# Rework of the layer-0 attention phase and the final affine: causal mask on the vector engine, modulation sums by half-width transposes, last column chunk on GpSimd

A Trainium2 kernel in raw Bass, reviewed for correctness before it was run.

## The reference

~~~python
import math
import jax, jax.numpy as jnp
from jax import lax
import numpy as np
D_MODEL = 2048
BATCH = 1
SEQ = 256
DEPTH = 2
N_MIXERS = 2
N_A_LAYERS = (DEPTH + 1) // 2
N_B_LAYERS = DEPTH // 2
DA_HEAD_DIM = 128
DA_HEADS = D_MODEL // (2 * DA_HEAD_DIM)
SW_HEAD_DIM = 64
SW_HEADS = D_MODEL // SW_HEAD_DIM
SW_KV_HEADS = SW_HEADS // 8
SW_GROUP = SW_HEADS // SW_KV_HEADS
SW_QKV_WIDTH = (SW_HEADS + 2 * SW_KV_HEADS) * SW_HEAD_DIM
WINDOW = 128
Q_BLOCK = 128
D_FF = 4 * D_MODEL
ROPE_THETA = 10000.0
LN_EPS = 1e-5
ALPHA = (2 * DEPTH) ** 0.25
BETA = (8 * DEPTH) ** -0.25
N_MOD = 6
kernel_name = "hybrid_diffattn_swa_sink_deepnorm_adaln"
def rope_tables(seq, dim):
    inv = 1.0 / (ROPE_THETA ** (jnp.arange(0, dim, 2, dtype=jnp.float32) / dim))
    ang = jnp.arange(seq, dtype=jnp.float32)[:, None] * inv[None, :]
    return jnp.cos(ang), jnp.sin(ang)
def apply_rope(x, cos, sin):
    bshape = (x.shape[1],) + (1,) * (x.ndim - 3) + (cos.shape[-1],)
    cs = cos.reshape(bshape).astype(x.dtype)
    sn = sin.reshape(bshape).astype(x.dtype)
    x1, x2 = jnp.split(x, 2, axis=-1)
    return jnp.concatenate([x1 * cs - x2 * sn, x2 * cs + x1 * sn], axis=-1)
def layer_norm(x, g, b):
    xf = x.astype(jnp.float32)
    mu = jnp.mean(xf, axis=-1, keepdims=True)
    var = jnp.mean(jnp.square(xf - mu), axis=-1, keepdims=True)
    y = (xf - mu) * lax.rsqrt(var + LN_EPS)
    return (y * g.astype(jnp.float32) + b.astype(jnp.float32)).astype(x.dtype)
def diff_attention(h, w_qkv, w_o, lq1, lk1, lq2, lk2, subln_g, layer_idx, cos, sin):
    B, S, _ = h.shape
    H, d = DA_HEADS, DA_HEAD_DIM
    q, k, v = jnp.split(h @ w_qkv, 3, axis=-1)
    q = apply_rope(q.reshape(B, S, 2 * H, d), cos, sin) * (d ** -0.5)
    k = apply_rope(k.reshape(B, S, 2 * H, d), cos, sin)
    v = v.reshape(B, S, H, 2 * d)
    lam_init = 0.8 - 0.6 * math.exp(-0.3 * layer_idx)
    f32 = jnp.float32
    lam = (jnp.exp(jnp.sum(lq1.astype(f32) * lk1.astype(f32)))
           - jnp.exp(jnp.sum(lq2.astype(f32) * lk2.astype(f32))) + lam_init)
    nb = S // Q_BLOCK
    q_blocks = q.reshape(B, nb, Q_BLOCK, 2 * H, d).transpose(1, 0, 2, 3, 4)
    kpos = jnp.arange(S)
    def block(args):
        qb, n = args
        s = jnp.einsum('bqhd,bkhd->bhqk', qb, k).astype(f32)
        qpos = n * Q_BLOCK + jnp.arange(Q_BLOCK)
        s = jnp.where(kpos[None, :] <= qpos[:, None], s, -jnp.inf)
        p = jax.nn.softmax(s, axis=-1).reshape(B, H, 2, Q_BLOCK, S)
        a = (p[:, :, 0] - lam * p[:, :, 1]).astype(v.dtype)
        return jnp.einsum('bhqk,bkhe->bqhe', a, v)
    o = lax.map(block, (q_blocks, jnp.arange(nb)))
    o = o.transpose(1, 0, 2, 3, 4).reshape(B, S, H, 2 * d)
    of = o.astype(f32)
    of = of * lax.rsqrt(jnp.mean(of * of, axis=-1, keepdims=True) + LN_EPS)
    o = (of * subln_g.astype(f32) * (1.0 - lam_init)).astype(h.dtype)
    return o.reshape(B, S, H * 2 * d) @ w_o
def sliding_window_attention(h, w_qkv, b_qkv, sinks, w_o, b_o, cos, sin):
    B, S, _ = h.shape
    H, KV, G, d = SW_HEADS, SW_KV_HEADS, SW_GROUP, SW_HEAD_DIM
    qkv = h @ w_qkv + b_qkv
    q = qkv[..., :H * d].reshape(B, S, KV, G, d)
    k = qkv[..., H * d:(H + KV) * d].reshape(B, S, KV, d)
    v = qkv[..., (H + KV) * d:].reshape(B, S, KV, d)
    q = apply_rope(q, cos, sin) * (d ** -0.5)
    k = apply_rope(k, cos, sin)
    nb = S // Q_BLOCK
    qb = q.reshape(B, nb, Q_BLOCK, KV, G, d)
    kb = k.reshape(B, nb, Q_BLOCK, KV, d)
    vb = v.reshape(B, nb, Q_BLOCK, KV, d)
    pad = ((0, 0), (1, 0), (0, 0), (0, 0), (0, 0))
    kw = jnp.concatenate([jnp.pad(kb, pad)[:, :-1], kb], axis=2)
    vw = jnp.concatenate([jnp.pad(vb, pad)[:, :-1], vb], axis=2)
    f32 = jnp.float32
    s = jnp.einsum('bnqkgd,bnjkd->bnkgqj', qb, kw).astype(f32)
    blk = jnp.arange(nb)[:, None]
    qpos = blk * Q_BLOCK + jnp.arange(Q_BLOCK)[None, :]
    kpos = blk * Q_BLOCK - Q_BLOCK + jnp.arange(2 * Q_BLOCK)[None, :]
    diff = qpos[:, :, None] - kpos[:, None, :]
    valid = (diff >= 0) & (diff < WINDOW) & (kpos[:, None, :] >= 0)
    s = jnp.where(valid[None, :, None, None], s, -jnp.inf)
    sink = sinks.astype(f32).reshape(1, 1, KV, G, 1, 1)
    m = jnp.maximum(jnp.max(s, axis=-1, keepdims=True), sink)
    e = jnp.exp(s - m)
    p = e / (jnp.sum(e, axis=-1, keepdims=True) + jnp.exp(sink - m))
    o = jnp.einsum('bnkgqj,bnjkd->bnqkgd', p.astype(v.dtype), vw)
    return o.reshape(B, S, H * d) @ w_o + b_o
def squared_relu_mlp(h, w_up, w_down):
    return jnp.square(jax.nn.relu(h @ w_up)) @ w_down
def setup_inputs(seed: int = 0) -> dict:
    key = jax.random.key(seed)
    ks = jax.random.split(key, 24)
    f32 = jnp.float32
    def nrm(k, shape, s):
        return jax.random.normal(k, shape, f32) * s
    D = D_MODEL
    return {
        "x": nrm(ks[0], (BATCH, SEQ, D), 1.0),
        "c": nrm(ks[1], (BATCH, D), 1.0),
        "w_ada": nrm(ks[2], (DEPTH, D, N_MOD * D), 0.2 * D ** -0.5),
        "b_ada": nrm(ks[3], (DEPTH, N_MOD * D), 0.02),
        "ln_mix_g": 1.0 + nrm(ks[4], (DEPTH, D), 0.02),
        "ln_mix_b": nrm(ks[5], (DEPTH, D), 0.02),
        "ln_mlp_g": 1.0 + nrm(ks[6], (DEPTH, D), 0.02),
        "ln_mlp_b": nrm(ks[7], (DEPTH, D), 0.02),
        "w_up": nrm(ks[8], (DEPTH, D, D_FF), D ** -0.5),
        "w_down": nrm(ks[9], (DEPTH, D_FF, D), BETA * D_FF ** -0.5),
        "a_w_qkv": nrm(ks[10], (N_A_LAYERS, D, 3 * D), D ** -0.5),
        "a_w_o": nrm(ks[11], (N_A_LAYERS, D, D), BETA * D ** -0.5),
        "a_lambda_q1": nrm(ks[12], (N_A_LAYERS, DA_HEAD_DIM), 0.1),
        "a_lambda_k1": nrm(ks[13], (N_A_LAYERS, DA_HEAD_DIM), 0.1),
        "a_lambda_q2": nrm(ks[14], (N_A_LAYERS, DA_HEAD_DIM), 0.1),
        "a_lambda_k2": nrm(ks[15], (N_A_LAYERS, DA_HEAD_DIM), 0.1),
        "a_subln_g": 1.0 + nrm(ks[16], (N_A_LAYERS, 2 * DA_HEAD_DIM), 0.02),
        "b_w_qkv": nrm(ks[17], (N_B_LAYERS, D, SW_QKV_WIDTH), D ** -0.5),
        "b_b_qkv": nrm(ks[18], (N_B_LAYERS, SW_QKV_WIDTH), 0.02),
        "b_sinks": nrm(ks[19], (N_B_LAYERS, SW_HEADS), 0.5),
        "b_w_o": nrm(ks[20], (N_B_LAYERS, D, D), BETA * D ** -0.5),
        "b_b_o": nrm(ks[21], (N_B_LAYERS, D), 0.02),
    }
def reference(x, c, w_ada, b_ada, ln_mix_g, ln_mix_b, ln_mlp_g, ln_mlp_b, w_up, w_down,
              a_w_qkv, a_w_o, a_lambda_q1, a_lambda_k1, a_lambda_q2, a_lambda_k2, a_subln_g,
              b_w_qkv, b_b_qkv, b_sinks, b_w_o, b_b_o):
    S = x.shape[1]
    cos_a, sin_a = rope_tables(S, DA_HEAD_DIM)
    cos_b, sin_b = rope_tables(S, SW_HEAD_DIM)
    c_act = jax.nn.silu(c)
    for i in range(DEPTH):
        mod = (c_act @ w_ada[i] + b_ada[i])[:, None, :]
        sh_a, sc_a, g_a, sh_m, sc_m, g_m = jnp.split(mod, N_MOD, axis=-1)
        h = x * (1.0 + sc_a) + sh_a
        if i % N_MIXERS == 0:
            j = i // N_MIXERS
            y = diff_attention(h, a_w_qkv[j], a_w_o[j], a_lambda_q1[j], a_lambda_k1[j],
                               a_lambda_q2[j], a_lambda_k2[j], a_subln_g[j], i, cos_a, sin_a)
        else:
            j = i // N_MIXERS
            y = sliding_window_attention(h, b_w_qkv[j], b_b_qkv[j], b_sinks[j], b_w_o[j],
                                         b_b_o[j], cos_b, sin_b)
        x = layer_norm(ALPHA * x + (1.0 + g_a) * y, ln_mix_g[i], ln_mix_b[i])
        h = x * (1.0 + sc_m) + sh_m
        y = squared_relu_mlp(h, w_up[i], w_down[i])
        x = layer_norm(ALPHA * x + (1.0 + g_m) * y, ln_mlp_g[i], ln_mlp_b[i])
    return x
_drawn_inputs = setup_inputs
def setup_inputs(seed=0):
    import zlib
    import numpy as np
    out = dict(_drawn_inputs(seed))
    spreads = {}
    factors = {'a_lambda_q2': 3.091,
     'a_lambda_k2': 3.1,
     'a_subln_g': 22.42,
     'b_b_qkv': 7.227,
     'b_sinks': 8.0,
     'b_b_o': 3.819}
    for name, (base, spread) in spreads.items():
        noise = np.random.default_rng([zlib.crc32(name.encode()), seed]).standard_normal(out[name].shape)
        drawn = base * np.exp(spread * noise) if base else spread * noise
        out[name] = __import__('jax').numpy.asarray(drawn.astype(out[name].dtype))
    for name, factor in factors.items():
        out[name] = (out[name] * factor).astype(out[name].dtype)
    return out
~~~

## The kernel before

This version passed the check below.

Parts that the change does not touch are left out, as marked.

~~~python
import math
from contextlib import ExitStack
import numpy as np
import concourse.bass as bass
from concourse import mybir
F32 = mybir.dt.float32
F32R = mybir.dt.float32r
BF16 = mybir.dt.bfloat16
ALU = mybir.AluOpType
ACT = mybir.ActivationFunctionType
AX_X = mybir.AxisListType.X
ds = bass.ds
P = 128
D = 2048
S = 256
NT = S // P
DEPTH = 2
KT = D // P
NC = 512
NCH = D // NC
SUB = 8
SPLITS = 6
Q = 4
RAW = 5
DFF = 4 * D
QUARTERS = DFF // D
HA, DHA = 8, 128
HB, DHB, KVB = 32, 64, 4
THETA = 10000.0
EPS = 1e-5
ALPHA = (2 * DEPTH) ** 0.25
LAM_INIT = 0.8 - 0.6 * math.exp(-0.3 * 0)
SCALE_A = DHA ** -0.5
SCALE_B = DHB ** -0.5
ADA_W = 1024
ADA_SLOTS = 4
PRE = 4 * KT
PRE_SLOTS = 12
PE_PIECES = [2, 6, 10] + [KT * j + n for j in (1, 2, 3) for n in (4, 6)]
BY_PE = len(PE_PIECES)
# ... lines 41 to 44 left out
MASKED = -1e30
T0_FIRST = 2
T0_B = T0_FIRST + 16 + 4 * QUARTERS
CHUNKS = [(0, 0), (0, 1), (1, 0), (1, 1), (0, 2), (1, 2), (0, 3), (1, 3)]
HALF = 4
TAIL = 2
FIRST_ADA = [6, 7]
MOD = {(0, "a"): 0, (0, "m"): 2, (1, "a"): 4, (1, "m"): 6}
MLP_BLOCKS = 28
MLP_ADA = {1: [5], 2: [1, 5], 4: [1, 3, 5, 7], 5: [0, 1, 3, 5, 7], 6: [0, 1, 3, 5, 6, 7], 7: [0, 1, 3, 4, 5, 6, 7]}
ADA_A = {0: [], 2: [4, 5], 4: [1, 3, 5, 7], 5: [0, 1, 2, 5, 6], 6: [0, 1, 2, 4, 6, 7], 7: [0, 1, 2, 4, 5, 6, 7],
         8: [0, 1, 2, 3, 4, 5, 6, 7]}
PIECES_A = [0, 2, 7, 7, 8, 8, 8, 7, 7, 7, 6, 7, 8, 7, 5, 2]
UNITS_A = 2 * HA
S_BASE = (UNITS_A, 0)
LEAD = (-4, -1, 2, 5)
FIRST_LEAD = (1, 4, 7, 10)
UNIT_AT = {24 * (u // 4 + 1) + (FIRST_LEAD if u < 4 else LEAD)[u % 4]: u for u in range(UNITS_A)}
PAIRED = [(0, 0), (0, 1), (1, 0), (1, 1), (0, 2), (1, 2), (0, 3), (1, 3)]
PAIRED_SUB = [(j, n) for j in range(2) for n in range(4)] + [(0, 4), (0, 5), (1, 4), (1, 5), (0, 6), (1, 6), (0, 7), (1, 7)]
PAIRED_RAW = [(0, 0), (0, 1), (1, 0), (1, 1), (2, 0), (3, 0), (2, 1), (3, 1)]
PAIRED_SECOND = (13, 54)
# ... lines 67 to 74 left out
UNITS_B = HB
UNIT_AT_B = {8 * (50 + i) + 3 + k: 8 * i + k for i in range(NCH) for k in range(8)}
MLP_HALVES = (12, 2)
MLP_GATE = (8, 0)
READY = 6
# ... lines 80 to 101 left out
def trunk(nc, x_in, c_in, w_ada, b_ada, ln_mix_g, ln_mix_b, ln_mlp_g, ln_mlp_b, w_up, w_down,
          a_w_qkv, a_w_o, a_lambda_q1, a_lambda_k1, a_lambda_q2, a_lambda_k2, a_subln_g,
          b_w_qkv, b_b_qkv, b_sinks, b_w_o, b_b_o, ident_in, mask_in, rope_a_in, rope_b_in, out):
    with ExitStack() as ctx:
# ... lines 106 to 111 left out
        def sem(name):
            return ctx.enter_context(nc.semaphore(name))
# ... lines 114 to 154 left out
        R, RR, SQ = work[:, 0], work[:, 1], work[:, 2]
# ... lines 156 to 176 left out
        pair = ctx.enter_context(nc.psum_tensor("pair", [P, 2, NT, NC], F32))
        turn = ctx.enter_context(nc.psum_tensor("turn", [P, 2, 2 * NC], F32))
# ... lines 179 to 188 left out
        T = [turn[:, 0].rearrange("p (k s) -> p k s", s=S), turn[:, 1].rearrange("p (k s) -> p k s", s=S)]
# ... lines 190 to 219 left out
        bc_arrived = [sem("bc_arrived0"), sem("bc_arrived1")]
        bc_free = [sem("bc_free0"), sem("bc_free1")]
        step = sem("step")
        pstep = sem("pstep")
        loads = sem("loads")
        cleared = sem("cleared")
        vec_in = sem("vec_in")
        silu_e = sem("silu_e")
        lam_in = sem("lam_in")
        silu_ready = sem("silu_ready")
        x_loaded = [sem(f"x_loaded{i}") for i in range(NCH)]
        x_affine = sem("x_affine")
        stored = sem("stored")
        slots = {}
        for name in ("s0", "s1", "a0", "a1", "pv", "ot"):
            slots[name] = (sem(name + "_full"), sem(name + "_free"))
        nb_ready = sem("nb_ready")
        a_ready = sem("a_ready")
        et_ready = sem("et_ready")
        ssq_ready = sem("ssq_ready")
        orstd_ready = sem("orstd_ready")
        oh_ready = sem("oh_ready")
        den_ready = sem("den_ready")
        y_clear = sem("y_clear")
        kz_ready = sem("kz_ready")
# ... lines 245 to 253 left out
        def wait(eng, s, value):
            if not (isinstance(value, int) and value <= 0):
                eng.wait_ge(s, value)
        def span(start, n):
            return slice(start, start + n)
        def w_rows(w, row, col):
            return w[span(row, 4 * P), span(col, NC)].rearrange("(k p) n -> p k n", p=P)
        def ada_src(layer, part, half, kt):
            col = part * D + half * ADA_W
            return w_ada[layer, kt * P:(kt + 1) * P, span(col, ADA_W)]
        block = ctx.enter_context(nc.Block())
        @block.sync
        def _(sp):
            st = State()
            def load_ada(src):
                a = st.ada
                if a.n >= PRE + ADA_SLOTS:
                    sp.wait_ge(ada_added, a.at(1))
                sp.dma_start(ada_w[:, a.n % ADA_SLOTS], src).then_inc(ada_arrived[a.n % ADA_SLOTS], 16)
                a.n += 1
            def load_pre(n):
                a = st.ada
                for a.n in range(a.n, a.n + n):
                    old = a.n - PRE_SLOTS
                    if old in PE_PIECES:
                        sp.wait_ge(piece_taken, pe_pieces(old) + 1)
                    elif old >= 0:
                        sp.wait_ge(ada_added, ADA_SLOTS + BY_PE + old + 1 - pe_pieces(old))
                    i, kt = a.n // KT, a.n % KT
                    src = w_ada[0, span(kt * P, P), 0:2 * D].rearrange("p (a n) -> p a n", a=2)[:, :, span(i * NC, NC)]
# ... lines 284 to 286 left out
            def load_raw(quarter, src):
                if quarter >= RAW:
                    sp.wait_ge(used, raw_used(quarter - RAW))
                slot = quarter % RAW
                sp.dma_start(raw[:, slot], src).then_inc(raw_arrived[slot], 16)
            def load_half(v, q):
                load_raw(Q * v + q, w_rows(a_w_qkv[0], (2 * v + q // 2) * 4 * P, q % 2 * D))
            def load_block(src, ada=(), ada_of=None):
                b = st.block
                for q in range(Q):
# ... lines 297 to 300 left out
                b.n += 1
            def half_stream(layer, part, half):
                k = iter(range(KT))
                return lambda: ada_src(layer, part, half, next(k))
# ... lines 305 to 335 left out
            load_pre(3)
            sp.dma_start(mask32[:], mask_in).then_inc(loads, 16)
            sp.dma_start(rope_a[:], rope_a_in.rearrange("(t p) c f -> p t c f", p=P)).then_inc(loads, 16)
            sp.dma_start(rope_b[:], rope_b_in.rearrange("(t p) c f -> p t c f", p=P)).then_inc(loads, 16)
            load_pre(10)
            load_half(1, 2)
# ... lines 342 to 356 left out
            for j in range(2, NCH):
                load_block(lambda q: w_rows(a_w_o[0], q * 4 * P, j * NC), ADA_A[PIECES_A[12 + j]], of_a)
            def mlp(layer):
                def up(f, j):
                    col = f * D + j * NC
# ... lines 362 to 372 left out
                    load_block(src, mlp_pieces(b, 2 * len(parts)), of)
            mlp(0)
            for j in (4, 0, 1, 2, 3):
                load_block(lambda q: w_rows(b_w_qkv[0], q * 4 * P, j * NC))
            for i in range(2):
                load_block(paired(b_w_o[0], i))
            for j in range(2, NCH):
                load_block(lambda q: w_rows(b_w_o[0], q * 4 * P, j * NC))
            mlp(1)
            out_v = out.rearrange("o (t p) d -> p (o t) d", p=P)
            for i in range(NT * NCH):
                t, j = i // NCH, i % NCH
                sp.wait_ge(x_affine, 3 * NCH + i + 1)
                sp.dma_start(out_v[:, t, j * NC:(j + 1) * NC], x[:, t, j * NC:(j + 1) * NC]).then_inc(stored, 16)
            sp.wait_ge(stored, 16 * NT * NCH)
        @block.scalar
        def _(act):
            st = State()
            def split_hi(n):
                b = st.block
                slot, k = raw_place(b.n, n)
                act.wait_ge(raw_arrived[slot], 16 * ((Q * b.n + raw_order(b.n)[n][0]) // RAW + 1))
                act.wait_ge(used, b.at(0, SUB) + n + 1)
                act.activation(w_hi[:, (b.n * SUB + n) % SPLITS], raw[:, slot, k:k + 2],
                               ACT.Copy).then_inc(hi_ready, 1)
# ... lines 398 to 412 left out
            def up_relu(b, pp):
                block_done(b)
                wait(act, t_full[0], st.t0.at())
                act.activation(R, pair[:, pp], ACT.Relu).then_inc(evacuated, 1)
            def up_square(j):
                def run():
                    act.wait_ge(t_full[0], st.t0.at(1))
                    wait(act, f_ready, st.up.at())
                    act.activation(SQ.rearrange("p t n -> p (t n)"), turn[:, 0], ACT.Square)
# ... lines 422 to 425 left out
            def turned_half(dst, t, scale):
                def run():
                    act.wait_ge(t_full[0], st.t0.at(1))
                    act.activation(dst[:, :, t * P:(t + 1) * P], T_a, ACT.Copy, scale=scale).then_inc(t_free[0], 1)
                    st.t0.n += 1
                return run
            def turned_pair(dst, b, t, scale):
                def run():
                    act.wait_ge(t_full[0], st.t0.at(1))
                    act.activation(dst[:, :, t * P:(t + 1) * P],
                                   pair[:, (b + 1) % 2, t].rearrange("p (k s) -> p k s", s=P), ACT.Copy,
# ... lines 437 to 439 left out
            def k_turned(t):
                def run():
                    wait(act, y_clear, 2)
                    act.wait_ge(t_full[0], st.t0.at(1))
                    src = pair[:, 0, t].rearrange("p (k s) -> p k s", s=P)
                    for a in range(2):
# ... lines 446 to 683 left out
        def _(dve):
# ... lines 685 to 695 left out
            def pre_tile():
# ... lines 697 to 704 left out
                else:
                    dve.wait_ge(ada_added, ADA_SLOTS + BY_PE + n - pe_pieces(n))
                    ins = dve.scalar_tensor_tensor(dst, src, cvec[:, n % KT:n % KT + 1], dst, ALU.mult, ALU.add)
                ins.then_inc(ada_added, 1)
            def ada_tile():
                a = st.ada
                kt, half = a.n % KT, (a.n // KT) % 2
                src = ada_w[:, a.n % ADA_SLOTS]
                dve.wait_ge(ada_arrived[a.n % ADA_SLOTS], a.at(1 - PRE // ADA_SLOTS, 16, over=ADA_SLOTS))
                if kt == 0:
                    ins = dve.tensor_scalar(acc[:, half], src, cvec[:, 0:1], None, ALU.mult)
                else:
                    dve.wait_ge(ada_added, a.at(ADA_SLOTS))
                    ins = dve.scalar_tensor_tensor(acc[:, half], src, cvec[:, kt:kt + 1],
                                                   acc[:, half], ALU.mult, ALU.add)
                ins.then_inc(ada_added, 1)
                a.n += 1
            def pre_out(j):
                at = slice(4 * j, 4 * j + 4)
                to, bias = (v[:, 0:2 * KT].rearrange("p (a k) -> p a k", a=2)[:, :, at] for v in (mod, bvec))
                dve.wait_ge(t_full[1], st.t1.at(1))
                dve.tensor_tensor(to, turn[:, 1, span(j % 2 * NC, 8)].rearrange("p (a k) -> p a k", a=2), bias,
                                  ALU.add).then_inc(t_free[1], 1)
                st.t1.n += 1
                dve.wait_ge(t_free[1], st.t1.at())
                link(dve.tensor_scalar(s1[:, at], mod[:, KT + 4 * j:KT + 4 * j + 4], 1.0, None, ALU.add))
            def mod_out(layer, part, slot, half, at=1):
                def run():
                    dve.wait_ge(t_full[1], st.t1.at(1))
                    dve.tensor_tensor(mod[:, span(slot * KT + half * 8, 8)], turn[:, at, 0:8],
                                      bvec[:, span(layer * 6 * KT + part * KT + half * 8, 8)],
                                      ALU.add).then_inc(t_free[1], 1)
                    st.t1.n += 1
                return run
            def mod_turned(layer, part, slot, half):
                def run():
                    at = mod[:, span(slot * KT + half * 8, 8)]
                    dve.wait_ge(t_full[1], st.t1.at(1))
                    link(dve.tensor_reduce(at, turn[:, 1].rearrange("p (k s) -> p k s", s=P), AX_X, ALU.add))
                    dve.tensor_tensor(at, at, bvec[:, span(layer * 6 * KT + part * KT + half * 8, 8)],
                                      ALU.add).then_inc(t_free[1], 1)
                    st.t1.n += 1
                return run
            def gate_part(half, k):
                def run():
                    if k == 0:
                        bc_wait(half, 1)
                    dve.wait_ge(t_full[1], st.t1.at(1))
                    dve.scalar_tensor_tensor(gate[:, half * ADA_W + k * NC:half * ADA_W + (k + 1) * NC],
                                             turn[:, 0, 0:NC], 1.0, bc[:, half, k], ALU.add,
                                             ALU.add).then_inc(t_free[1], 1)
                    st.t1.n += 1
                    if k == 1:
                        dve.wait_ge(t_free[1], st.t1.at())
                        dve.sem_inc(bc_free[half], 1)
                return run
            def gate_out(half, slot=None):
                def run():
                    sl = half if slot is None else slot
                    bc_wait(sl, 1)
                    dve.wait_ge(t_full[1], st.t1.at(1))
                    dve.scalar_tensor_tensor(gate[:, half * ADA_W:(half + 1) * ADA_W], turn[:, 1], 1.0,
                                             bc[:, sl].rearrange("p a n -> p (a n)"),
                                             ALU.add, ALU.add).then_inc(t_free[1], 1)
                    st.t1.n += 1
                    dve.wait_ge(t_free[1], st.t1.at())
                    dve.sem_inc(bc_free[sl], 1)
                return run
            def bc_wait(slot, rows):
                st.bc_units[slot] += 16 * rows
                dve.wait_ge(bc_arrived[slot], st.bc_units[slot])
            def block_done(b):
                dve.wait_ge(used, (b + 1) * SUB + SPLITS)
            def block_(before=None, later=None, n0=0, n1=SUB, ada=(), hooks=None, beside=None, at=2):
                for n in range(n0, n1):
                    split_lo(n)
# ... lines 781 to 797 left out
            def up_lo(i):
                def run():
                    dve.wait_ge(t_free[0], st.t0.at(1))
                    dve.tensor_tensor(f_lo[:, 4 * i:4 * i + 4], chunk(SQ), f_hi[:, 4 * i:4 * i + 4].bitcast(F32),
                                      ALU.subtract).then_inc(f_ready, 1)
# ... lines 803 to 857 left out
            J = NCH - 1
# ... lines 859 to 999 left out
            def affine(site, j):
                def run():
                    bc_wait(j % 2, 2)
                    link(dve.tensor_tensor(cols(x, j), cols(x, j), over_t(bc[:, j % 2, 0]), ALU.mult))
                    dve.tensor_tensor(cols(x, j), cols(x, j), over_t(bc[:, j % 2, 1]), ALU.add).then_inc(x_affine, 1)
                    st.affine += 1
                    dve.wait_ge(x_affine, st.affine)
                    dve.sem_inc(bc_free[j % 2], 1)
                return run
            def affine_last(t, j):
                at = (slice(None), t, slice(j * NC, (j + 1) * NC))
                dve.wait_ge(last_arrived, 16 * 8)
                dve.wait_ge(xn_ready, 8 * 3 + 4 * t + j + 1)
                link(dve.tensor_tensor(x[at], x[at], ada_w[:, j, 0:NC], ALU.mult))
                dve.tensor_tensor(x[at], x[at], ada_w[:, j, NC:2 * NC], ALU.add).then_inc(x_affine, 1)
            dve.sem_inc(lo_ready, SUB)
            dve.sem_inc(ada_added, ADA_SLOTS + BY_PE)
# ... lines 1017 to 1024 left out
            def lambda_dots():
# ... lines 1026 to 1028 left out
                link(dve.tensor_tensor(prod, quad[:, :, 0], quad[:, :, 1], ALU.mult))
                dve.tensor_reduce(lam[:, 0:2], prod, AX_X, ALU.add).then_inc(lam_in, 1)
            def constants():
                dve.wait_ge(loads, 16 * 3)
# ... lines 1033 to 1059 left out
            lambda_dots()
            tiles(8)
            first_chunk(2, 0)
            tiles(8)
            lambdas()
            constants()
            tiles(8)
            first_chunk(3, 4, ada=FIRST_ADA, hooks={7: lambda: rope_qk(0, 0, SUB + 6)})
            def attend(m):
                def row_max(u):
                    nk = (u % 2 + 1) * P
                    dve.wait_ge(slots["s0"][0], u + 1)
                    dve.tensor_reduce(small[:, u % 2, 1, 0:2], scores_a.rearrange("p (h k) -> p h k", h=2)[:, :, 0:nk],
                                      AX_X, ALU.max, negate=True).then_inc(nb_ready, 1)
                def combine(u):
                    nk = (u % 2 + 1) * P
                    sm = small[:, u % 2]
                    dve.wait_ge(slots["s0"][1], u + 1)
                    wait(dve, slots["a0"][0], u)
                    wait(dve, orstd_ready, u - 1)
                    dve.scalar_tensor_tensor(sm[:, 3, 0:1], sm[:, 2, 0:1], EPS, sm[:, 2, 0:1], ALU.mult, ALU.mult)
                    link(dve.reciprocal(sm[:, 5, 1:2], sm[:, 2, 1:2]))
                    link(dve.scalar_tensor_tensor(sm[:, 6, 0:1], sm[:, 2, 0:1], lam[:, 4:5], sm[:, 5, 1:2],
                                                  ALU.mult, ALU.mult))
                    dve.scalar_tensor_tensor(a_a[:, 0:nk], p_a[:, 1, 0:nk], sm[:, 6, 0:1], p_a[:, 0, 0:nk],
# ... lines 1085 to 1088 left out
                    for e in range(2):
                        at = (slice(None), 2 * j + e, slice(qt * P, (qt + 1) * P))
                        ins = dve.scalar_tensor_tensor(f_lo[at], turned_a[:, e * P:(e + 1) * P], gsub[:, e:e + 1],
                                                       f_hi[at].bitcast(F32), ALU.mult, ALU.subtract)
                    ins.then_inc(h_ready, 1)
                if m - 11 in UNIT_AT:
                    lo(UNIT_AT[m - 11])
                if m - 5 in UNIT_AT:
                    combine(UNIT_AT[m - 5])
                if m - 4 in UNIT_AT:
                    row_max(UNIT_AT[m - 4])
            sums = {4: {5: gate_part(0, 0)}, 5: {0: gate_part(0, 1)}, 6: {5: gate_part(1, 0)}, 7: {0: gate_part(1, 1)},
                    9: {6: mod_out(0, 3, 2, 0, at=0)}, 11: {6: mod_out(0, 3, 2, 1, at=0)},
                    13: {6: mod_out(0, 4, 3, 0, at=0)}}
            for i in range(2, 14):
                block_(before=rope_qk if i % 3 and i < 12 else None, at=5 if i == 2 else 3, ada=ADA_A[PIECES_A[i]],
                       hooks=sums.get(i), beside=attend)
            st.t0.n += 16
            st.h += UNITS_A
            block_(ada=ADA_A[PIECES_A[14]], beside=attend,
                   hooks={1: lambda: out_a(0, SUB * 14 - 1)(12, 0), 3: lambda: out_a(1)(13, 1)})
            block_(before=out_a(2), ada=ADA_A[PIECES_A[15]], hooks={5: known_a, 6: mod_out(0, 4, 3, 1, at=0)})
            def mlp(layer, site, g):
                norm(site, layer, g)
                block_(n0=READY)
                dve.wait_ge(y_clear, (1, 3)[layer])
                halves, gate_at = MLP_HALVES[layer], MLP_GATE[layer]
                for b in range(8 * QUARTERS - 1):
# ... lines 1117 to 1132 left out
            def attend_b(m):
                def row_max(u):
# ... lines 1135 to 1139 left out
                    dve.tensor_reduce(small[:, u % 2, 1, 0:2], scores_b[u % 2][:, :, 0:width], AX_X, ALU.max,
                                      negate=True).then_inc(nb_ready, 1)
                def share(u):
                    nk = (u % 2 + 1) * P
# ... lines 1144 to 1167 left out
            block_(beside=attend_b,
                   hooks={1: lambda: out_b_first(0, SUB * 55 - 1)(53, 1), 2: gate_out(0, 1), 3: lambda: out_b(1)(54, 0),
                          4: lambda: out_b_second(0), 6: gate_out(1, 1)})
            block_(before=out_b(2), hooks={5: known_b})
            mlp(1, 3, 0)
            tail(4, 0)
            shift_mean(4, 0)
            affine_last(0, 0)
            affine_last(0, 1)
            tail(4, 1)
            affine_last(0, 2)
            shift_mean(4, 1)
            for t, j in ((0, 3), (1, 0), (1, 1), (1, 2), (1, 3)):
                affine_last(t, j)
        @block.gpsimd
        def _(pool):
            st = State()
            def link(ins):
                st.steps += 1
                ins.then_inc(pstep, 1)
                pool.wait_ge(pstep, st.steps)
            def power(out_, in_, s):
                pool.tensor_tensor(out_, in_, minus_half[:, 0:in_.shape[-1]], ALU.pow).then_inc(s, 1)
            def site(i):
                for t in range(NT):
                    pool.wait_ge(var_ready, 2 * i - 1 + t)
                    power(rstd[:, t:t + 1], rstd[:, 2 + t:3 + t], rstd_ready)
            pool.memset(R[:, 0, 0:P], 0.0).then_inc(cleared, 1)
            pool.memset(R[:, 0, P:], 0.0).then_inc(cleared, 1)
            pool.memset(zeros[:], 0.0).then_inc(zeroed, 1)
            pool.memset(ones[:], 1.0)
            link(pool.memset(minus_half[:], -0.5))
            for u in range(UNITS_A):
                sm = small[:, u % 2]
                pool.wait_ge(ssq_ready, u + 1)
                wait(pool, slots["pv"][1], u - 1)
                link(pool.tensor_tensor(sm[:, 7, 1:2], sm[:, 4, 0:1], sm[:, 3, 0:1], ALU.add))
                power(sm[:, 7, 0:1], sm[:, 7, 1:2], orstd_ready)
            site(1)
            pool.wait_ge(h_ready, 28)
            pool.memset(y[:], 0.0).then_inc(y_clear, 1)
            site(2)
            pool.wait_ge(h_ready, 36)
            for a in range(2):
                ins = pool.memset(k_b[(1 - a) * DHB:(2 - a) * DHB, a], 0.0)
            ins.then_inc(y_clear, 1)
            site(3)
            pool.wait_ge(h_ready, 76)
            pool.memset(y[:], 0.0).then_inc(y_clear, 1)
            site(4)
        @block.tensor
        def _(pe):
            st = State()
            tcount = (st.t0, st.t1)
            def turn_tile(i, src):
                wait(pe, t_free[i], tcount[i].at())
                for k in range(4):
                    for t in range(NT):
                        mm = pe.transpose(T[i][:, k, t * P:(t + 1) * P], src[:, t, k * P:(k + 1) * P], ident[:])
                mm.then_inc(t_full[i], 1)
                tcount[i].n += 1
            def mod_sum(at=1):
                pe.wait_ge(ada_added, st.ada.at(KT + ADA_SLOTS))
                wait(pe, t_free[1], st.t1.at())
                if at == 0:
                    pe.wait_ge(t_free[0], st.t0.at())
                half = (st.ada.n // KT) % 2
                for k in range(8):
                    mm = pe.matmul(turn[:, at, k:k + 1], acc[:, half, k * P:(k + 1) * P], ones[:, 0:1],
                                   start=True, stop=True)
                mm.then_inc(t_full[1], 1)
                st.ada.n += KT
                st.t1.n += 1
            def mod_turn():
                pe.wait_ge(ada_added, st.ada.at(KT + ADA_SLOTS))
                wait(pe, t_free[1], st.t1.at())
                half = (st.ada.n // KT) % 2
                for k in range(8):
                    mm = pe.transpose(turn[:, 1, k * P:(k + 1) * P], acc[:, half, k * P:(k + 1) * P], ident[:])
                mm.then_inc(t_full[1], 1)
                st.ada.n += KT
                st.t1.n += 1
            def gate_sum():
                pe.wait_ge(ada_added, st.ada.at(KT + ADA_SLOTS))
                wait(pe, t_free[1], st.t1.at())
                half = (st.ada.n // KT) % 2
                for k in range(2):
                    mm = pe.matmul(turn[:, 1, k * NC:(k + 1) * NC], ones[:], acc[:, half, k * NC:(k + 1) * NC],
                                   start=True, stop=True)
                mm.then_inc(t_full[1], 1)
                st.ada.n += KT
                st.t1.n += 1
            def gate_half(half, k):
                def run():
                    pe.wait_ge(ada_added, st.ada.at(KT + ADA_SLOTS))
                    pe.wait_ge(t_free[1], st.t1.at())
                    pe.wait_ge(t_free[0], st.t0.at())
                    pe.matmul(turn[:, 0, 0:NC], ones[:], acc[:, half, k * NC:(k + 1) * NC],
                              start=True, stop=True).then_inc(t_full[1], 1)
                    st.t1.n += 1
                    if k == 1:
# ... lines 1269 to 1273 left out
            def turn_pair(src, t, is_ready):
                def run():
# ... lines 1276 to 1278 left out
                    for k in range(4):
                        mm = pe.transpose(pair[:, (b + 1) % 2, t, k * P:(k + 1) * P], src[:, t, k * P:(k + 1) * P],
                                          ident[:])
                    mm.then_inc(t_full[0], 1)
                    st.t0.n += 1
                return run
            def turn_half(t):
                def run():
                    pe.wait_ge(roped, st.rope.at(1))
                    pe.wait_ge(t_free[0], st.t0.at())
                    pe.wait_ge(t_free[1], st.t1.at())
                    for k in range(4):
                        mm = pe.transpose(T_a[:, k], RR[:, t, k * P:(k + 1) * P], ident[:])
                    mm.then_inc(t_full[0], 1)
                    st.t0.n += 1
                    if t == 1:
# ... lines 1295 to 1405 left out
            def sum_end(i):
                n = KT * (i + 1)
                pe.wait_ge(ada_added, ADA_SLOTS + BY_PE + n - pe_pieces(n))
                for c in range(8):
                    mm = pe.matmul(sum_at(i, c), acc[:, i % 2, c * P:(c + 1) * P], ones[:, 0:1],
                                   start=False, stop=c == 7)
                mm.then_inc(t_full[1], 1)
                st.ada.n += KT
                st.t1.n += 1
# ... lines 1415 to 1433 left out
            pe.wait_ge(silu_ready, 1)
            pe.transpose(turn[:, 0, 0:P], R[:, 0, 0:P], ident[:]).then_inc(t_full[0], 1)
            pe.wait_ge(zeroed, 1)
            sum_begin(0)
# ... lines 1438 to 1441 left out
            for i in range(1, 4):
                mm = pe.transpose(turn[:, 0, i * P:(i + 1) * P], R[:, 0, i * P:(i + 1) * P], ident[:])
            mm.then_inc(t_full[0], 1)
            st.t0.n += T0_FIRST
            sum_piece(10)
# ... lines 1447 to 1463 left out
                half_subtile(s)
            st.block.n += 2
            out_at = []
            def attend(g):
                def scores(u):
                    qt = u % 2
                    nk = (qt + 1) * P
                    pe.wait_ge(t_free[0], st.t0.at())
                    wait(pe, slots["s0"][1], u)
                    for h in range(2):
                        k = u // 2 % 2 * 2 + h
                        o = scores_a[:, h * 2 * P:h * 2 * P + nk]
                        pe.matmul(o, q_a[:, k, qt * P:(qt + 1) * P], k_a[:, k, 0:nk], start=True, stop=False)
                        mm = pe.matmul(o[:, qt * P:nk], ident16[:], mask[:, P:2 * P], start=False, stop=True)
                    mm.then_inc(slots["s0"][0], 1)
                def turn_a(u):
                    pe.wait_ge(a_ready, u + 1)
                    wait(pe, slots["a0"][1], u)
                    pe.wait_ge(h_ready, 4 + out_at[0])
                    for k in range(u % 2 + 1):
                        mm = pe.transpose(turned_a[:, k * P:(k + 1) * P], a_a[:, k * P:(k + 1) * P], ident[:])
                    mm.then_inc(slots["a0"][0], 1)
                    out_at[1] = u + 1
                def values(u):
                    qt, c = u % 2, u // 2 % 2 * 2 * P
                    pe.wait_ge(evacuated, 2 + 3 * (u // 4 + 1))
# ... lines 1490 to 1508 left out
                    turn_a(UNIT_AT[g - 3])
                if g in UNIT_AT:
                    scores(UNIT_AT[g])
            out_at += [0, 0]
            pe.wait_ge(t_free[1], st.t1.at())
            for i in range(2, 12):
                hooks = {2: turn_half(0), 3: turn_half(1)} if i % 3 and i > 2 else {}
                if i == 2:
                    hooks = {0: turn_half(0), 1: turn_half(1), 5: turn_half(0), 7: turn_half(1)}
                if i in (4, 6):
                    hooks[1], hooks[4] = gate_half(i // 2 - 2, 0), gate_half(i // 2 - 2, 1)
                if i in (9, 11):
                    hooks[1] = lambda: mod_sum(0)
                block_(h_hi, h_lo, hooks=hooks, beside=attend)
            def block_pair(beside, hooks, need, at_start=None):
                b = st.block.n
                for s in range(2 * SUB):
                    j, n = PAIRED_SUB[s]
                    pe.wait_ge(lo_ready, SUB * (b + 1) + s + 1)
                    if n == 0:
                        pe.wait_ge(evacuated, b + 1 + j)
                        pe.wait_ge(t_free[0], st.t0.at())
                        pe.wait_ge(t_free[1], st.t1.at())
                    pe.wait_ge(h_ready, need(n))
                    w, wl = weights(b + s // SUB, s % SUB)
                    for k in range(2):
                        kt = 2 * n + k
                        for t in range(NT):
                            o, at = pair[:, (b + j) % 2, t], slice(t * P, (t + 1) * P)
                            pe.matmul(o, f_hi[:, kt, at], w[:, k], start=kt == 0, stop=False)
                            pe.matmul(o, f_hi[:, kt, at], wl[:, k], start=False, stop=False)
                            mm = pe.matmul(o, f_lo[:, kt, at], w[:, k], start=False, stop=kt == KT - 1)
                    mm.then_inc(used, 1)
                    beside(SUB * b + s)
                    if s in hooks:
                        hooks[s]()
                st.block.n += 2
            block_pair(attend, {SUB + 1: lambda: mod_sum(0)}, lambda n: 4 + 2 * (n + 1))
            block_(f_hi, f_lo, beside=attend)
            block_tail(f_hi, f_lo, hooks={5: lambda: mod_sum(0)}, site=1)
            def f_needs():
                pe.wait_ge(f_ready, st.up.at())
            def turn_up_count():
                turn_up()
                st.up.n += 1
            def mlp(layer, site, base):
                block_first(site, base)
                halves, gate_at = MLP_HALVES[layer], MLP_GATE[layer]
                def one(i, hooks, last=False):
                    if i < 4:
                        hooks[1] = turn_up_count
# ... lines 1560 to 1571 left out
            def attend_b(g):
                def scores(u):
                    i, k, rows, qt, q = unit_b(u)
                    x, nk = scores_b[qt], (qt + 1) * P
                    pe.wait_ge(t_free[0], st.t0.at())
                    wait(pe, slots[f"s{qt}"][1], S_BASE[qt] + u // 2)
                    pe.matmul(x[:, :, 0:nk], ident16[:],
                              mask[:, 2 * P - nk:2 * P].unsqueeze(1).broadcast_to([P, 2, nk]),
# ... lines 1580 to 1607 left out
            def t_taken():
                pe.wait_ge(t_free[0], st.t0.at())
            def k_there():
                pe.wait_ge(kz_ready, 1)
            def q_there(i):
                return lambda: pe.wait_ge(roped, 8 + i + 1)
            kk_flat = kk.rearrange("p t g a e -> p t (g a e)")
            block_(h_hi, h_lo, hooks={2: turn_pair(kk_flat, 0, k_there), 3: turn_pair(kk_flat, 1, k_there)})
# ... lines 1616 to 1623 left out
_INS = ['x', 'c', 'w_ada', 'b_ada', 'ln_mix_g', 'ln_mix_b', 'ln_mlp_g', 'ln_mlp_b', 'w_up', 'w_down',
# ... lines 1625 to 1637 left out
def kernel(**inputs):
# ... lines 1639 to 1642 left out
    for name in _INS:
        a = np.ascontiguousarray(inputs[name])
        arrays[f"in_{name}_dram"] = a
        args.append(nc.dram_tensor(f"in_{name}_dram", a.shape, mybir.dt.from_np(a.dtype), kind="ExternalInput").ap())
    for name, a in shape_constants().items():
        arrays[f"const_{name}_dram"] = a
        args.append(nc.dram_tensor(f"const_{name}_dram", a.shape, F32, kind="ExternalInput").ap())
    args.append(nc.dram_tensor("out_0_dram", (1, S, D), F32, kind="ExternalOutput").ap())
# ... lines 1651 to 1654 left out
~~~

## The change

The change takes work off the tensor engine during layer 0. The causal mask of the differential attention is added by the vector engine to the scores in PSUM, instead of by a second matmul. Three modulation vectors are summed by four-block transposes plus a free-axis reduce, in two halves per vector, following the existing `gate_half`/`gate_part` scheme. At the end of the kernel, GpSimd takes the last 512-column affine of each row tile, so the vector engine finishes earlier and the output DMAs wait on one semaphore per producer.

~~~diff
--- before.py
+++ after.py
@@ -228,8 +228,9 @@
         lam_in = sem("lam_in")
         silu_ready = sem("silu_ready")
         x_loaded = [sem(f"x_loaded{i}") for i in range(NCH)]
         x_affine = sem("x_affine")
+        x_affine_pool = sem("x_affine_pool")
         stored = sem("stored")
         slots = {}
         for name in ("s0", "s1", "a0", "a1", "pv", "ot"):
             slots[name] = (sem(name + "_full"), sem(name + "_free"))
@@ -381,9 +382,12 @@
             mlp(1)
             out_v = out.rearrange("o (t p) d -> p (o t) d", p=P)
             for i in range(NT * NCH):
                 t, j = i // NCH, i % NCH
-                sp.wait_ge(x_affine, 3 * NCH + i + 1)
+                if j == 3:
+                    sp.wait_ge(x_affine_pool, t + 1)
+                else:
+                    sp.wait_ge(x_affine, 3 * NCH + 3 * t + j + 1)
                 sp.dma_start(out_v[:, t, j * NC:(j + 1) * NC], x[:, t, j * NC:(j + 1) * NC]).then_inc(stored, 16)
             sp.wait_ge(stored, 16 * NT * NCH)
         @block.scalar
         def _(act):
@@ -744,8 +748,17 @@
                     dve.tensor_tensor(at, at, bvec[:, span(layer * 6 * KT + part * KT + half * 8, 8)],
                                       ALU.add).then_inc(t_free[1], 1)
                     st.t1.n += 1
                 return run
+            def mod_part(layer, part, slot, half, k):
+                def run():
+                    at = mod[:, span(slot * KT + half * 8 + 4 * k, 4)]
+                    dve.wait_ge(t_full[1], st.t1.at(1))
+                    link(dve.tensor_reduce(at, T_a, AX_X, ALU.add))
+                    dve.tensor_tensor(at, at, bvec[:, span(layer * 6 * KT + part * KT + half * 8 + 4 * k, 4)],
+                                      ALU.add).then_inc(t_free[1], 1)
+                    st.t1.n += 1
+                return run
             def gate_part(half, k):
                 def run():
                     if k == 0:
                         bc_wait(half, 1)
@@ -1068,8 +1081,10 @@
             def attend(m):
                 def row_max(u):
                     nk = (u % 2 + 1) * P
                     dve.wait_ge(slots["s0"][0], u + 1)
+                    at = scores_a.rearrange("p (h k) -> p h k", h=2)[:, :, nk - P:nk]
+                    link(dve.tensor_tensor(at, at, mask32[:, P:2 * P].unsqueeze(1).broadcast_to([P, 2, P]), ALU.add))
                     dve.tensor_reduce(small[:, u % 2, 1, 0:2], scores_a.rearrange("p (h k) -> p h k", h=2)[:, :, 0:nk],
                                       AX_X, ALU.max, negate=True).then_inc(nb_ready, 1)
                 def combine(u):
                     nk = (u % 2 + 1) * P
@@ -1097,10 +1112,11 @@
                     combine(UNIT_AT[m - 5])
                 if m - 4 in UNIT_AT:
                     row_max(UNIT_AT[m - 4])
             sums = {4: {5: gate_part(0, 0)}, 5: {0: gate_part(0, 1)}, 6: {5: gate_part(1, 0)}, 7: {0: gate_part(1, 1)},
-                    9: {6: mod_out(0, 3, 2, 0, at=0)}, 11: {6: mod_out(0, 3, 2, 1, at=0)},
-                    13: {6: mod_out(0, 4, 3, 0, at=0)}}
+                    9: {5: mod_part(0, 3, 2, 0, 0)}, 10: {0: mod_part(0, 3, 2, 0, 1)},
+                    11: {5: mod_part(0, 3, 2, 1, 0)}, 12: {0: mod_part(0, 3, 2, 1, 1)},
+                    13: {5: mod_part(0, 4, 3, 0, 0)}, 14: {0: mod_part(0, 4, 3, 0, 1)}}
             for i in range(2, 14):
                 block_(before=rope_qk if i % 3 and i < 12 else None, at=5 if i == 2 else 3, ada=ADA_A[PIECES_A[i]],
                        hooks=sums.get(i), beside=attend)
             st.t0.n += 16
@@ -1176,9 +1192,9 @@
             affine_last(0, 1)
             tail(4, 1)
             affine_last(0, 2)
             shift_mean(4, 1)
-            for t, j in ((0, 3), (1, 0), (1, 1), (1, 2), (1, 3)):
+            for t, j in ((1, 0), (1, 1), (1, 2)):
                 affine_last(t, j)
         @block.gpsimd
         def _(pool):
             st = State()
@@ -1213,9 +1229,16 @@
             ins.then_inc(y_clear, 1)
             site(3)
             pool.wait_ge(h_ready, 76)
             pool.memset(y[:], 0.0).then_inc(y_clear, 1)
-            site(4)
+            for t in range(NT):
+                pool.wait_ge(var_ready, 7 + t)
+                power(rstd[:, t:t + 1], rstd[:, 2 + t:3 + t], rstd_ready)
+                at = (slice(None), t, slice(3 * NC, D))
+                pool.wait_ge(last_arrived, 16 * 8)
+                pool.wait_ge(xn_ready, 8 * 3 + 4 * t + 4)
+                link(pool.tensor_tensor(x[at], x[at], ada_w[:, 3, 0:NC], ALU.mult))
+                pool.tensor_tensor(x[at], x[at], ada_w[:, 3, NC:2 * NC], ALU.add).then_inc(x_affine_pool, 1)
         @block.tensor
         def _(pe):
             st = State()
             tcount = (st.t0, st.t1)
@@ -1246,8 +1269,21 @@
                     mm = pe.transpose(turn[:, 1, k * P:(k + 1) * P], acc[:, half, k * P:(k + 1) * P], ident[:])
                 mm.then_inc(t_full[1], 1)
                 st.ada.n += KT
                 st.t1.n += 1
+            def mod_half(k):
+                def run():
+                    pe.wait_ge(ada_added, st.ada.at(KT + ADA_SLOTS))
+                    pe.wait_ge(t_free[1], st.t1.at())
+                    pe.wait_ge(t_free[0], st.t0.at())
+                    half = (st.ada.n // KT) % 2
+                    for i in range(4):
+                        mm = pe.transpose(T_a[:, i], acc[:, half, (4 * k + i) * P:(4 * k + i + 1) * P], ident[:])
+                    mm.then_inc(t_full[1], 1)
+                    st.t1.n += 1
+                    if k == 1:
+                        st.ada.n += KT
+                return run
             def gate_sum():
                 pe.wait_ge(ada_added, st.ada.at(KT + ADA_SLOTS))
                 wait(pe, t_free[1], st.t1.at())
                 half = (st.ada.n // KT) % 2
@@ -1472,10 +1508,9 @@
                     wait(pe, slots["s0"][1], u)
                     for h in range(2):
                         k = u // 2 % 2 * 2 + h
                         o = scores_a[:, h * 2 * P:h * 2 * P + nk]
-                        pe.matmul(o, q_a[:, k, qt * P:(qt + 1) * P], k_a[:, k, 0:nk], start=True, stop=False)
-                        mm = pe.matmul(o[:, qt * P:nk], ident16[:], mask[:, P:2 * P], start=False, stop=True)
+                        mm = pe.matmul(o, q_a[:, k, qt * P:(qt + 1) * P], k_a[:, k, 0:nk], start=True, stop=True)
                     mm.then_inc(slots["s0"][0], 1)
                 def turn_a(u):
                     pe.wait_ge(a_ready, u + 1)
                     wait(pe, slots["a0"][1], u)
@@ -1517,9 +1552,9 @@
                     hooks = {0: turn_half(0), 1: turn_half(1), 5: turn_half(0), 7: turn_half(1)}
                 if i in (4, 6):
                     hooks[1], hooks[4] = gate_half(i // 2 - 2, 0), gate_half(i // 2 - 2, 1)
                 if i in (9, 11):
-                    hooks[1] = lambda: mod_sum(0)
+                    hooks[1], hooks[4] = mod_half(0), mod_half(1)
                 block_(h_hi, h_lo, hooks=hooks, beside=attend)
             def block_pair(beside, hooks, need, at_start=None):
                 b = st.block.n
                 for s in range(2 * SUB):
@@ -1542,9 +1577,9 @@
                     beside(SUB * b + s)
                     if s in hooks:
                         hooks[s]()
                 st.block.n += 2
-            block_pair(attend, {SUB + 1: lambda: mod_sum(0)}, lambda n: 4 + 2 * (n + 1))
+            block_pair(attend, {SUB + 1: mod_half(0), SUB + 4: mod_half(1)}, lambda n: 4 + 2 * (n + 1))
             block_(f_hi, f_lo, beside=attend)
             block_tail(f_hi, f_lo, hooks={5: lambda: mod_sum(0)}, site=1)
             def f_needs():
                 pe.wait_ge(f_ready, st.up.at())
~~~

## The check

The check is the build for the chip, then a run in the instruction-level simulator with its race detector on. The run must end, and the outputs must be finite and agree with the reference within bounds. The ways it can end:

A. it passes
B. a data race: two accesses to the same memory (SBUF, PSUM or DRAM) that nothing orders, a PSUM bank conflict among them
C. a semaphore race: a wait that different increments can meet, or an increment or clear that is not ordered with a wait and can change what the wait sees
D. deadlock or hang: instructions wait on each other for ever, whether the build finds the cycle, the simulator stops, or the run times out
E. NaN or inf turns up in an output or on the way
F. wrong values: finite, but they differ from the reference by more than the check allows
G. a read of memory that was never written or still holds another tile's data, or an access out of bounds
H. the build refuses the kernel: no space, an operand or instruction that the hardware rules do not allow, or a check of the builder such as low-precision accumulation
I. the chip stops the program with an error

## The review, before the run

**Modulation sums: `mod_half` on PE, `mod_part` on DVE (highest risk).** Each `mod_half(k)` adds one to `t_full[1]` and to PE's `st.t1`. Each `mod_part` must answer with one `t_free[1]`.

PE now issues six: two in block 9, two in block 11, and two in the pair 12–13 through `{SUB + 1: mod_half(0), SUB + 4: mod_half(1)}`. DVE lists six in `sums`: 9/10, 11/12 and 13/14. The table is consumed only by `for i in range(2, 14)` with `hooks=sums.get(i)`, so the last key read is 13.

Block 14 is a separate call with its own `hooks={1: ..., 3: ...}`. The entry `14: {0: mod_part(0, 4, 3, 0, 1)}` is therefore never called. The old table ended at 13, and `gate_part` ends at 7, so neither reached this limit.

Consequences:
- `mod[:, 3*16+4 : 3*16+8]` (part 4, slot 3, half 0, k=1) has no writer. `pre_out` writes only slots 0 and 1, and the other handlers of this phase write other columns. These four columns are part of the scale of the layer-0 MLP. They hold the fill value, NaN, when the scale for site 1 is formed.
- DVE is one behind on `t1` from then on. The `mod_out(0, 4, 3, 1, at=0)` in block 15 has its wait met by the unanswered `mod_half(1)`. It reads transposed partial products as sums, so half 1 of slot 3 is wrong but finite.
- That early `mod_out` frees the count that PE's `mod_sum(0)` in `block_tail` waits for. DVE reaches subtile 6 of block 15 after about 121 finished subtiles, and PE at hook 5 should be past that. PE therefore probably does not stop here.
- A stop is certain later if the run gets there. `block_pair` at block 53 waits `t_free[1], st.t1.at()`. DVE's next free would be `gate_out(0, 1)` in block 55, which needs block 53 finished.
- If the hidden PE `block_` or `block_tail` waits on `t_free[1]` at its start, the stop comes at block 14 or 15, before the NaN is read. The separate `t_taken` callback suggests that `block_` has no such wait.

**`acc` reuse.** `ada_tile` with `kt == 0` has no wait of its own and relies on an earlier handler. Counting pieces, unit 8 starts at block 10, n=4, after handler 10:0. Unit 9 starts at block 12, n=6, after 12:0. Both are safe.

**`T_a` bank.** `turn_half` and `mod_half` both wait on `t_free[0]` and `t_free[1]`. The block 11 hook order 1, 2, 3, 4 is the pattern that block 4 already uses. Transposing 128×128 pieces of `acc` and reducing over X gives the right column sums.

**Mask on DVE.** `nk - P:nk` equals the old `qt * P:nk`. DVE waits on `s0` full, writes fp32 in place, links, then reduces into `nb_ready`. PE reuse waits on `slots["s0"][1]`. There is one PSUM input and one SBUF input, which the Trainium skill's PSUM page allows. With the second matmul gone, `start=True, stop=True` is correct. `constants()` already waits for the mask load. The one open point is whether `mask32` stays intact after its cast, since its declaration is hidden.

**Final affine on GpSimd.** DVE increments `x_affine` in the order (0,0), (0,1), (0,2), (1,0), (1,1), (1,2), which matches `3 * NCH + 3 * t + j + 1`. `x_affine_pool` reaches 1 then 2, matching `t + 1`. Pool's `xn_ready` waits are 28 and 32. The t=0 wait precedes the t=1 `power`, and chunk (0,3) should not need the t=1 `rstd`. The multiply-to-add dependence goes through `link`. All operands are in SBUF.

**Least trusted place:** the `sums` entry with key 14 against `range(2, 14)`. What remains open is whether the unwritten scale columns surface as NaN before the count mismatch stops the engines. DVE runs ahead of PE into the site-1 normalisation, so the NaN probably comes first.

A 2%, B 5%, C 1%, D 35%, E 43%, F 4%, G 9%, H 1%, I 0%

Forecast: E

## The result

The version read memory that it had not written, or went out of bounds.

~~~text
RuntimeError: Attempt to read data for sbuf tensor mod_76 (id: 33) accessed memory that's partially uninitialized
~~~

## The repair

A later version passed the same check. Against the failing version:

~~~diff
--- before.py
+++ after.py
@@ -1109,26 +1109,26 @@
                 if m - 11 in UNIT_AT:
                     lo(UNIT_AT[m - 11])
                 if m - 5 in UNIT_AT:
                     combine(UNIT_AT[m - 5])
                 if m - 4 in UNIT_AT:
                     row_max(UNIT_AT[m - 4])
             sums = {4: {5: gate_part(0, 0)}, 5: {0: gate_part(0, 1)}, 6: {5: gate_part(1, 0)}, 7: {0: gate_part(1, 1)},
                     9: {5: mod_part(0, 3, 2, 0, 0)}, 10: {0: mod_part(0, 3, 2, 0, 1)},
                     11: {5: mod_part(0, 3, 2, 1, 0)}, 12: {0: mod_part(0, 3, 2, 1, 1)},
-                    13: {5: mod_part(0, 4, 3, 0, 0)}, 14: {0: mod_part(0, 4, 3, 0, 1)}}
+                    13: {5: mod_part(0, 4, 3, 0, 0)}}
             for i in range(2, 14):
                 block_(before=rope_qk if i % 3 and i < 12 else None, at=5 if i == 2 else 3, ada=ADA_A[PIECES_A[i]],
                        hooks=sums.get(i), beside=attend)
             st.t0.n += 16
             st.h += UNITS_A
             block_(ada=ADA_A[PIECES_A[14]], beside=attend,
-                   hooks={1: lambda: out_a(0, SUB * 14 - 1)(12, 0), 3: lambda: out_a(1)(13, 1)})
+                   hooks={0: mod_part(0, 4, 3, 0, 1), 1: lambda: out_a(0, SUB * 14 - 1)(12, 0), 3: lambda: out_a(1)(13, 1)})
             block_(before=out_a(2), ada=ADA_A[PIECES_A[15]], hooks={5: known_a, 6: mod_out(0, 4, 3, 1, at=0)})
             def mlp(layer, site, g):
                 norm(site, layer, g)
                 block_(n0=READY)
                 dve.wait_ge(y_clear, (1, 3)[layer])
                 halves, gate_at = MLP_HALVES[layer], MLP_GATE[layer]
                 for b in range(8 * QUARTERS - 1):
                     it, i = b // 8, b % 8
                     last = it == QUARTERS - 1
~~~

## Which parts matter

Each of these was run through the same check:

- only the part of the repair at lines 1118 to 1118 (from `13: {5: mod_part(0, 4, 3, 0, 0)}, 14: {0: mod_part(0, 4, 3, 0, 1)}}`) of the failing version: read memory that it had not written, or went out of bounds, as before
- only the part of the repair at lines 1125 to 1125 (from `hooks={1: lambda: out_a(0, SUB * 14 - 1)(12, 0), 3: lambda: out_a(1)(1`) of the failing version: passed the check

## Why

**The fault.** The change splits three modulation sums into two halves each; the fourth stays with `mod_sum(0)` and `mod_out`. PE fills `T_a` with `mod_half(0)` and then `mod_half(1)`. DVE reduces each half with `mod_part(..., 0)` in one block and `mod_part(..., 1)` at subtile 0 of the next block.

For the third sum, the second half was written as `14: {0: mod_part(0, 4, 3, 0, 1)}` in `sums`. That table is read in one place, `hooks=sums.get(i)`, inside `for i in range(2, 14)`. The last key looked up is therefore 13.

Block 14 is a separate call after the loop. It carries its own dictionary, `hooks={1: lambda: out_a(0, SUB * 14 - 1)(12, 0), 3: lambda: out_a(1)(13, 1)}`, so the entry under 14 never runs. The old table ended at 13 because `mod_out` did its whole vector in one handler.

**The arithmetic.** `mod_part` writes `mod[:, span(slot * KT + half * 8 + 4 * k, 4)]`. With slot 3, half 0 and k 1 the start is 3·16 + 0 + 4 = 52, so columns 52 to 55 are never written. Its k = 0 partner writes 48 to 51, and `mod_out(0, 4, 3, 1, at=0)` in block 15 writes 56 to 63.

Slot 3 holds part 4, which by the reference's split order is `sc_m`, the scale of the layer-0 MLP. A read that spans columns 52 to 55 together with written neighbours fits the message "accessed memory that's partially uninitialized" on `mod_76`.

**Second effect, not run.** PE issues six `mod_half` fills on `t_full[1]`, and DVE answers five before block 15. The `mod_out` of block 15 would then be released by the unanswered sixth fill. It could read transposed pieces in `turn[:, 0, 0:8]` instead of sums, and `t_free[1]` would stay one short for PE's later waits. The simulator stopped on the unwritten read, so no run shows these effects.

**The repair.** The line that cures is the one adding `0: mod_part(0, 4, 3, 0, 1)` to the hooks of block 14. It gives columns 52 to 55 their writer. It also restores the missing answer on `t_free[1]`, at the same place relative to its partner as 9/10 and 11/12 have. Applied alone it passed the check. It supplies the real value, so it is a cure and not a way to quiet the checker.

Removing the key 14 from `sums` only drops an entry that nothing reads. Applied alone it failed as before.

The other parts of the change stand unaltered in the passing version: the mask add on DVE, the affine on GpSimd and the split `x_affine_pool` waits. They have nothing to do with this fault.

**Not settled.** The message does not name the reading instruction, and the lines that use `mod` for site 1 are left out. Which reader stopped the run, and whether the `mod_out` of block 15 had already taken the wrong fill, cannot be told.

## On a chip

By the code it would do harm: nothing writes four columns of the layer-0 MLP scale before use, so any result would depend on whatever SBUF held there, and the `t_full[1]`/`t_free[1]` exchange would be one answer short. This rests on the code alone; no chip run is shown.

## The review in hindsight

The review found the cause. "The entry `14: {0: mod_part(0, 4, 3, 0, 1)}` is therefore never called" is the deciding step, and its statement that columns 52 to 55 have no writer is right. The second half of the repair, which passed alone, confirms it.

It then chose the wrong letter. "They hold the fill value, NaN, when the scale for site 1 is formed" follows the data past the read and assumes that the NaN itself is what gets reported. In this run the tool stopped at the access to unwritten bytes. Having written "has no writer", the review already had a read of never-written memory, which is G by its wording, yet G got 9% against 43% for E.

It also gave 35% to a stop, from the count mismatch. Its own ordering, with the read of the unwritten columns before any stop, agrees with the run, and following that ordering through would have taken weight from D as well.

## What to carry to other kernels

When one handler is split into two that run in neighbouring trips, check that the last one still falls inside the loop that reads the table: compare the largest key with the end of the `range`, and look for trips written out by hand after the loop with their own hooks. Pair each fill on the producer with a handler that is actually called, and name the exact columns each handler writes. If some columns have no writer, a simulator run that reaches a read of them may stop at that read, as here, before any NaN further on.
